# Two hybrid transformer blocks with attention, state-space mixing and feed-forward layers

A Trainium2 kernel in Tile, and a series of changes to it. Each change is traced through the code, then its result is given.

The kernel keeps 512 tokens in four tiles of 128 rows and takes its working pages from `Arena`, which hands out 2048-byte SBUF rings. Weights arrive by DMA into `raw` tiles, and `split` cuts each fp32 value into an fp32r high part, written by ScalarE, and a remainder, written by VectorE; TensorE accumulates three products of these parts in PSUM. `quick` adds a matrix product to `X` by a seven-product block scheme: `X[q][0]` needs products 1 and 2, `X[q][1]` needs 1, 6, 5 and 3, `X[2 + q][1]` needs 1, 6, 7 and 5, and `X[2 + q][0]` needs 1, 6, 7 and 4, whose sign is carried in `W4`. `Forms` prepares the left operands of these products from pairs of pages. The framework orders the engines by the recorded reads and writes of each tile, and slots of a tag are reused when the last access to the older tile is done.

## The inputs

The reference program's inputs, by name, type and shape:

~~~text
x: float32 [1, 512, 1024]
rel_bias: float32 [32, 18]
ln1_g: float32 [1, 1024]
w_in: float32 [1, 1024, 10128]
b_gate: float32 [1, 3072]
w_a: float32 [1, 384, 1024]
pool_w: float32 [1, 4, 256, 256]
pool_scale: float32 [1, 1024]
w_b: float32 [1, 1024, 1024]
ssd_conv_w: float32 [1, 4, 1536]
ssd_conv_b: float32 [1, 1536]
ssd_dt_bias: float32 [1, 16]
ssd_a_log: float32 [1, 16]
ssd_d: float32 [1, 16]
ssd_norm_w: float32 [1, 1024]
w_c: float32 [1, 1024, 1024]
w_o: float32 [1, 1024, 1024]
ln2_g: float32 [1, 1024]
ffn_w_up: float32 [1, 1024, 5632]
ffn_conv_w: float32 [1, 3, 5632]
ffn_conv_b: float32 [1, 5632]
ffn_w_down: float32 [1, 2816, 1024]
final_g: float32 [1024]
attn_norm_2: float32 [2, 1024]
w_in_2: float32 [2, 1024, 7424]
diff_q_norm_2: float32 [2, 64]
diff_k_norm_2: float32 [2, 64]
diff_lam_q1_2: float32 [2, 64]
diff_lam_k1_2: float32 [2, 64]
diff_lam_q2_2: float32 [2, 64]
diff_lam_k2_2: float32 [2, 64]
diff_subln_2: float32 [2, 128]
ret_decay_fwd_2: float32 [2, 4]
ret_decay_bwd_2: float32 [2, 4]
ret_group_norm_2: float32 [2, 512]
gqa_q_norm_2: float32 [2, 64]
gqa_k_norm_2: float32 [2, 64]
w_branch_2: float32 [2, 3, 512, 1024]
w_out_2: float32 [2, 1024, 1024]
mlp_norm_2: float32 [2, 1024]
w_mlp_in_2: float32 [2, 1024, 4096]
w_mlp_out_2: float32 [2, 4096, 1024]
~~~

## The kernel

This version passes the check below. Parts that the changes do not touch are left out, as marked.

~~~python
import math
from contextlib import ExitStack, contextmanager
import numpy as np
import concourse.bass as bass
import concourse.tile as tile
from concourse import mybir
from concourse._compat import with_exitstack
F32 = mybir.dt.float32
F32R = mybir.dt.float32r
AF = mybir.ActivationFunctionType
ALU = mybir.AluOpType
AX = mybir.AxisListType
P = 128
S = 512
D = 1024
NT = S // P
KD = D // P
EPS = 1e-6
MASKED = -1e30
NPAGES = 47
RAWS = 5
HALVES = 6
ZONE = 10
RING = 768
AHEAD = 2
GROUPS = ((128, 1), (512, 4), (2048, 16))
QO, KO, VO, POOLO, ZO, XBCO, DTO, GATEO = 0, 1152, 2304, 3456, 4480, 5504, 7040, 7056
DFF1 = 2816
class Page:
    def __init__(self, arena, i, t):
        self.arena, self.i, self.t = arena, i, t
    def free(self):
        a = self.arena
        a.clock += 1
        assert a.used[self.i]
        a.used[self.i] = False
        a.stamp[self.i] = a.clock
class Arena:
    def __init__(self, pool, n):
        self.rings = [pool.ring(2048, name=f"page{i}") for i in range(n)]
        self.stamp = [0] * n
        self.used = [False] * n
        self.clock = 0
        self.count = 0
    def alloc(self, dt, short=False):
        free = [i for i, u in enumerate(self.used) if not u]
        if not free:
            raise RuntimeError("no page left")
        i = min(free, key=lambda j: ((j < ZONE) != short, self.stamp[j]))
        self.used[i] = True
        self.count += 1
        return Page(self, i, self.rings[i].tile([P, 512], dt, name=f"pg{self.count}"))
class Forms:
    def __init__(self, body):
        self.body, self.raws, self.blocks, self.pages, self.half = body, [], [], [], None
    def add(self, r):
        self.raws.append(r)
        if len(self.raws) == 2:
            self.make(*self.raws)
            self.raws = []
    def make(self, r1, r2):
        B = self.body
        v, c, d = B.nc.vector, slice(0, 256), slice(256, 512)
        s, w = B.pgs(2, True)
        v.tensor_tensor(s.t[:, c], r1.t[:, d], r2.t[:, d], op=ALU.add)
        v.tensor_tensor(r1.t[:, d], r1.t[:, c], r1.t[:, d], op=ALU.subtract)
        v.tensor_tensor(s.t[:, d], s.t[:, c], r1.t[:, c], op=ALU.subtract)
        v.tensor_tensor(w.t[:, c], r2.t[:, c], s.t[:, d], op=ALU.subtract)
        out = []
        for x in (r1, r2, s):
            hi, lo = B.pair(1)
            B.split(hi[0].t, lo[0].t, x.t)
            out.append((hi[0], lo[0]))
            x.free()
        if self.half is None:
            hi, lo = B.pair(1)
            self.half = (hi[0], lo[0])
            h, o = self.half, c
            self.pages += self.half
        else:
            h, o, self.half = self.half, d, None
        B.split(h[0].t[:, o], h[1].t[:, o], w.t[:, c])
        w.free()
        self.pages += [x for y in out for x in y]
        at = lambda pg, sl: tuple(x.t[:, sl] for x in pg)
        self.blocks.append({1: at(out[0], c), 7: at(out[0], d), 2: at(out[1], c), 4: at(out[1], d), 5: at(out[2], c),
                            6: at(out[2], d), 3: at(h, o)})
    def free(self):
        assert not self.raws
        self.body.free(self.pages)
class Body:
    def __init__(self, ctx, tc, I, out):
        self.tc, self.nc, self.I, self.out = tc, tc.nc, I, out
        E = ctx.enter_context
        self.cp = E(tc.tile_pool(name="cp", bufs=1))
        self.wp = E(tc.tile_pool(name="wp", bufs=2))
        self.gp = E(tc.tile_pool(name="gp", bufs=1))
        self.pp = E(tc.tile_pool(name="pp", bufs=4, space=bass.MemoryType.PSUM))
        self.dp = E(tc.tile_pool(name="dp", bufs=1, space=bass.MemoryType.DRAM))
# ... lines 100 to 102 left out
        self.stats = self.cp.tile([P, RING], F32, name="stats")
    def nm(self, s):
        self.uid += 1
        return f"{s}{self.uid}"
    def mm(self):
        return self.pp.tile([P, 512], F32, tag="mm", name=self.nm("mm"), bufs=3)
    def ax(self):
        return self.pp.tile([P, 512], F32, tag="ax", name=self.nm("ax"), bufs=4)
    def po(self):
        return self.pp.tile([P, 512], F32, tag="po", name=self.nm("po"), bufs=1)
    def st(self, n):
        if self.ring + n > RING:
            self.ring = 0
        a = self.ring
        self.ring += n
        return self.stats[:, a:a + n]
    def pg(self):
        return self.arena.alloc(F32)
    def pgs(self, n, short=False):
        return [self.arena.alloc(F32, short) for _ in range(n)]
    def pair(self, n):
        return ([self.arena.alloc(F32R) for _ in range(n)], [self.arena.alloc(F32R) for _ in range(n)])
    def free(self, *xs):
        for x in xs:
            if isinstance(x, (list, tuple)):
                self.free(*x)
            else:
                x.free()
    @contextmanager
    def tmp(self, n=1):
        pages = self.pgs(n, True)
        yield pages[0].t if n == 1 else [p.t for p in pages]
        self.free(pages)
# ... lines 136 to 147 left out
    def pipe(self, n, *stages, order=None):
        for i in range(n + len(stages) - 1):
            for s in order or reversed(range(len(stages))):
                if 0 <= i - s < n:
                    stages[s](i - s)
            yield
    @staticmethod
    def chain(*gens):
        out = []
        for g in gens:
            out.append((yield from g))
        return out
    @staticmethod
    def take(g, n):
        for _ in range(n):
            yield next(g)
    def alone(self, g):
        return self.weave((g, 1))[0]
    def new_u(self):
        mk = lambda s: self.wp.tile([P, NT, KD, P], F32R, tag="U", name=self.nm(s), bufs=2)
        return mk("uh"), mk("ul")
    def gain(self, row):
        n = row.shape[0]
        g = self.pgs((n + 511) // 512)
        for i, p in enumerate(g):
            self.nc.scalar.dma_start(p.t, row[i * 512:(i + 1) * 512].partition_broadcast(P))
        return g
    def const(self, name, shape):
        t = self.cp.tile(shape, F32, name="c_" + name)
        self.nc.scalar.dma_start(t, self.I[name])
        return t
    def raw(self):
        return self.wp.tile([P, 1024], F32, tag="raw", name=self.nm("raw"), bufs=RAWS)
    def halve(self, t, n):
        hi = self.wp.tile([P, 1024], F32R, tag="whi", name=self.nm("whi"), bufs=HALVES)
        lo = self.wp.tile([P, 1024], F32R, tag="wlo", name=self.nm("wlo"), bufs=HALVES)
        m = t.shape[1]
        self.split(hi[:, :m], lo[:, :m], t)
        return [(hi[:, i:i + n], lo[:, i:i + n]) for i in range(0, m, n)]
    def wload(self, fill, kt, n):
        W = []
# ... lines 189 to 194 left out
    def wblk(self, w, k0, kt, c0, n):
        src = w[k0 * P:(k0 + kt) * P, c0:c0 + n].rearrange("(k p) n -> p k n", p=P)
        return self.wload(lambda to, a, b: self.nc.sync.dma_start(to, src[:, a:b]), kt, n)
    def wide(self, w, k0, kt, c0):
        h = kt // 2
        return [x for a in (0, h) for x in self.wblk(w, k0 + a, h, c0, 512)]
    def feat(self, ps, W, cols, rhs, nk):
        mm = self.nc.tensor.matmul
        for k in range(nk):
            hi, lo = W[k]
            uh, ul = rhs(k)
            mm(ps, hi[:, cols], uh, start=k == 0, stop=False)
            mm(ps, hi[:, cols], ul, start=False, stop=False)
            mm(ps, lo[:, cols], uh, start=False, stop=k == nk - 1)
    def tok(self, ps, W, lhs, a=0, b=None):
        mm = self.nc.tensor.matmul
        n = len(W)
        for k in range(a, n if b is None else b):
# ... lines 213 to 217 left out
    def u_feat(self, U, t0=0, t1=NT):
        return lambda k: (U[0][:, t0:t1, k, :], U[1][:, t0:t1, k, :])
    def u_tok(self, U, t):
        return lambda k: (U[0][:, t, k, :], U[1][:, t, k, :])
    def pair_feat(self, Pr):
        return lambda k: (Pr[0][k].t, Pr[1][k].t)
    def split(self, hi, lo, src):
        self.nc.scalar.copy(hi, src)
        self.nc.vector.tensor_tensor(lo, src, hi.bitcast(F32), op=ALU.subtract)
    def turn(self, srcs):
        pt = self.ax()
        for i, s in enumerate(srcs):
            self.nc.tensor.transpose(pt[:, i * P:(i + 1) * P], s, self.ident)
        return pt
    def cols(self, x, c):
        return x[:, c * P:(c + 1) * P]
    def power(self, out, x, n):
        self.nc.gpsimd.tensor_tensor(out, x, self.mhalf[:, :n], op=ALU.pow)
    def rstd(self, ss, n, eps):
        v, r = self.st(n), self.st(n)
        self.nc.vector.tensor_scalar(v, ss, eps, None, op0=ALU.add)
        self.power(r, v, n)
        return r
    def square_sum(self, x, ss):
        with self.tmp() as junk:
            self.nc.scalar.activation(junk, x, AF.Square, scale=1.0 / math.sqrt(D), accum_out=ss)
# ... lines 244 to 253 left out
    def norm_rows(self, x, g, ss=None):
        r = self.row_rstd(x, ss)
        xn = self.pgs(2, True)
        for h in range(2):
            self.nc.vector.scalar_tensor_tensor(xn[h].t, x[h].t, r, g[h].t, op0=ALU.mult, op1=ALU.mult)
        return xn
    def norm_turn(self, xn, U, t):
        for h in range(2):
            ps = self.turn([self.cols(xn[h].t, k) for k in range(4)])
            ps = ps.rearrange("p (k c) -> p k c", c=P)
            self.split(U[0][:, t, 4 * h:4 * h + 4, :], U[1][:, t, 4 * h:4 * h + 4, :], ps)
        self.free(xn)
    def load_x(self, X, t):
        for h in range(2):
            self.nc.sync.dma_start(X[t][h].t, self.I["x"][0, t * P:(t + 1) * P, 512 * h:512 * h + 512])
    def setup(self):
# ... lines 270 to 275 left out
        self.ones = self.cp.tile([P, P], F32, name="ones")
        nc.vector.memset(self.ones, 1.0)
        self.mhalf = self.cp.tile([P, 16], F32, name="mhalf")
        nc.vector.memset(self.mhalf, -0.5)
    def setup2(self):
# ... lines 281 to 290 left out
        c = self.cp.tile([P, 3 * P], F32, name="cols")
# ... lines 292 to 310 left out
        self.pool_rc, self.dtb, self.expA, self.dskip = tiles = [self.cp.tile([P, 16], F32, name=n) for n in ("prc", "dtb", "expA", "dsk")]
# ... lines 312 to 314 left out
        self.dt = self.cp.tile([P, NT, 16], F32, name="dt")
        self.low_r = self.cp.tile([P, P], F32R, name="low_r")
        nc.scalar.copy(self.low_r, self.low)
    def bias_vectors(self):
        nc, I = self.nc, self.I
        rb = self.cp.tile([64, 18], F32, name="relb")
# ... lines 321 to 323 left out
        for g in range(3):
            n = (384, 256, 64)[g]
            with self.tmp(2) as (oh, bv):
# ... lines 327 to 330 left out
                vec = self.dp.tile([6, n], F32, name=f"bvec{g}")
                nc.scalar.dma_start(vec, bv[0:6, :n])
            self.bvec.append(vec)
    def bias_skew(self, g):
        n = self.bvec[g].shape[1]
        for h in range(6):
            d = self.dp.tile([P, n], F32, name=f"skew{6 * g + h}")
            self.nc.sync.dma_start(d, self.bvec[g][h].partition_broadcast(P))
            self.skew.append(d)
    def toeplitz(self, dst, h, np_, n):
        d = self.skew[h]
        w = d.shape[1]
        self.nc.sync.dma_start(dst, bass.AP(tensor=d[:, :].tensor, offset=np_ - 1, ap=[[w - 1, np_], [1, n]]))
    def value_blocks(self, g):
        nc, w = self.nc, self.I["w_in"][0]
        n = 400 if g == 2 else 384
        def fill(h):
            rows = w[512 * h:512 * h + 512].rearrange("(k p) n -> p k n", p=P)
            def load(to, a, b):
                nc.sync.dma_start(to[:, :, :384], rows[:, a:b, VO + 384 * g:VO + 384 * g + 384])
                if g == 2:
                    nc.sync.dma_start(to[:, :, 384:], rows[:, a:b, DTO:DTO + 16])
            return load
        return [x for h in range(2) for x in self.wload(fill(h), 4, n)]
    def attn_proj(self, g, U, Ws=None):
        nc, I = self.nc, self.I
        w = I["w_in"][0]
        R = (1, 4, 16)[g]
        qT, kT = self.pgs(3), self.pgs(3)
        uf = self.u_feat(U)
        V = self.pgs(4)
        def qk():
            for dst, off, sc in ((qT, QO, 0.125), (kT, KO, 1.0)):
                for c0, n in ((0, 256), (256, 128)):
                    W = self.wblk(w, 0, KD, off + 384 * g + c0, n)
# ... lines 366 to 378 left out
        def values():
            W = Ws or self.value_blocks(g)
# ... lines 381 to 391 left out
        if g:
            self.free(V)
            V = self.pgs(4)
# ... lines 395 to 403 left out
    def attn_bias(self, g):
        nc = self.nc
        per = 2 if g == 0 else 4
        B = self.pgs((6 + per - 1) // per)
        if g == 2:
            for b in B:
                nc.gpsimd.memset(b.t, MASKED)
        for h in range(6):
            if g == 0:
# ... lines 413 to 420 left out
    def attn_group(self, g, qkv, o1):
# ... lines 422 to 424 left out
        B = self.attn_bias(g)
        KW = 256 if g == 0 else P
# ... lines 427 to 431 left out
        def scores(t):
            S_ = Sp[t] = self.pgs(len(B), True)
            OG[t] = o1[t] if g == 0 else self.pg()
            og = OG[t].t
            lo = low(t)
            k0 = (t - 1) * P if g == 0 else t * P
            for hs in ((0, 2), (1, 3), (4,), (5,)) if g == 0 else ((0, 2, 4), (1, 3, 5)):
                ps = self.ax()
                for i, h in enumerate(hs):
                    b0 = 64 * (h % 2)
                    nc.tensor.matmul(ps[:, i * KW + lo:(i + 1) * KW],
                                     qT[h // 2].t[b0:b0 + 64, t * P:(t + 1) * P],
                                     kT[h // 2].t[b0:b0 + 64, k0 + lo:k0 + KW], start=True, stop=True)
                for i, h in enumerate(hs):
                    nc.vector.tensor_tensor_reduce(out=at(S_, h, lo, KW), in0=ps[:, i * KW + lo:(i + 1) * KW],
                                                   in1=at(B, h, lo, KW), scale=1.0, scalar=-3e38, op0=ALU.add, op1=ALU.max,
                                                   accum_out=og[:, 384 + h:385 + h])
            nm = self.st(6)
            nc.vector.tensor_scalar(nm, og[:, 384:390], -1.0, None, op0=ALU.mult)
            for h in range(6):
                nc.scalar.activation(at(S_, h, lo, KW), at(S_, h, lo, KW), AF.Exp, bias=nm[:, h:h + 1], accum_out=og[:, 390 + h:391 + h])
        def turn(t):
            js = jobs(t)
            PT[t] = self.pgs((len(js) + 3) // 4, True)
            for i, pt in enumerate(PT[t]):
                part = js[4 * i:4 * i + 4]
                ps = self.turn([at(Sp[t], h, low(t) + b * P, low(t) + b * P + P) for h, b in part])
                n = len(part) * P
                if i % 2:
                    nc.scalar.copy(pt.t[:, :n], ps[:, :n])
# ... lines 462 to 464 left out
        def values(t):
            js = jobs(t)
            nb = len(js) // 6
            po = self.po()
            for i, (h, b) in enumerate(js):
                kb = (t - 1 + (low(t) + b * P) // P) if g == 0 else t
                nc.tensor.matmul(po[:, h * 64:(h + 1) * 64], self.cols(PT[t][i // 4].t, i % 4),
# ... lines 472 to 484 left out
    def attn_merge(self, o1):
# ... lines 486 to 492 left out
        for t in range(NT):
# ... lines 494 to 498 left out
            E = self.st(18)
            f = [E[:, 6 * i:6 * i + 6] for i in range(3)]
            for i in range(3):
                nc.vector.tensor_tensor(f[i], m[i], M, op=ALU.subtract)
            nc.scalar.activation(E, E, AF.Exp)
            for i in range(3):
# ... lines 505 to 508 left out
            hd = lambda x: x[:, :384].rearrange("p (h d) -> p h d", d=64)
            for i, eng in ((0, nc.vector), (1, nc.gpsimd), (2, nc.vector)):
                nc.vector.tensor_tensor(f[i], f[i], den, op=ALU.mult)
                eng.tensor_tensor(hd(v[i]), hd(v[i]), f[i].unsqueeze(2).to_broadcast([P, 6, 64]), op=ALU.mult)
            nc.vector.tensor_tensor(v[0][:, :384], v[0][:, :384], v[2][:, :384], op=ALU.add)
            nc.gpsimd.tensor_tensor(v[0][:, :384], v[0][:, :384], v[1][:, :384], op=ALU.add)
            yield
        self.free(o[1], o[2])
# ... lines 517 to 521 left out
    def gated(self, U, wg, g0, bias, y, wy, kt, acc, first, last, perm=False):
# ... lines 523 to 527 left out
        for i in range(8 + AHEAD):
            if i < 8:
                if i % 2 == 0:
                    Wg = self.wblk(wg, 0, KD, g0 + i * P, 256)
                pg = self.mm()
                self.feat(pg, Wg, slice(i % 2 * P, (i % 2 + 1) * P), uf, KD)
                T[i] = self.pg()
                nc.scalar.activation(T[i].t, pg, AF.Tanh, bias=0.0 if bias is None else bias[:, i:i + 1], scale=0.5)
                yield
            c = i - AHEAD
            if c < 0:
                continue
            o = c * P % nW
            if o == 0:
                if perm:
                    def load(to, a, b):
                        for h in range(2):
                            r = wy[256 * h:256 * h + 256, c * P:c * P + nW].rearrange("(k d) n -> d k n", d=64)
                            nc.sync.dma_start(to[64 * h:64 * h + 64], r[:, a:b])
                    Wy = self.wload(load, kt, nW)
                else:
                    Wy = self.wblk(wy, 0, kt, c * P, nW)
            py = self.mm()
            self.feat(py, Wy, slice(o, o + P), yf, kt)
            t = T.pop(c)
            if first:
                a = self.pg()
                acc.append(a)
                nc.vector.scalar_tensor_tensor(a.t, t.t, 1.0, py, op0=ALU.add, op1=ALU.mult)
            else:
                a = acc[c].t
                nc.vector.scalar_tensor_tensor(t.t, t.t, 1.0, py, op0=ALU.add, op1=ALU.mult)
                (nc.vector if last else nc.gpsimd).tensor_tensor(t.t if last else a, a, t.t, op=ALU.add)
            if last:
                acc[c].free()
                forms.add(t)
            else:
                t.free()
            yield
        self.free(y)
        return forms
    def pool_branch(self, U, yT, lead):
        nc, I = self.nc, self.I
        w = I["w_in"][0]
        uf = self.u_feat(U)
        wp = I["pool_w"][0].rearrange("g (k p) d -> p (g k) d", p=P)
        Wp = self.wload(lambda to, a, b: self.nc.sync.dma_start(to, wp[:, a:b]), 8, 256)
        def mix(g, d):
            df_ = self.pair_feat(d)
            for j in range(2):
                ps = self.mm()
                self.feat(ps, Wp[2 * g:2 * g + 2], slice(j * P, (j + 1) * P), df_, 2)
                h, l = self.pair(1)
                yT[0].append(h[0])
                yT[1].append(l[0])
                sc = self.pscale[:, 2 * g + j:2 * g + j + 1]
                nc.scalar.activation(h[0].t, ps, AF.Copy, scale=sc)
                nc.vector.scalar_tensor_tensor(l[0].t, ps, sc, h[0].t.bitcast(F32), op0=ALU.mult, op1=ALU.subtract)
            self.free(d)
        last = None
        for g in range(4):
            win = 2 << g
            W = self.wblk(w, 0, KD, POOLO + 256 * g, 256)
            d = ([], [])
            for j in range(2):
                ps = self.mm()
                self.feat(ps, W, slice(j * P, (j + 1) * P), uf, KD)
                with self.tmp(3) as (u, b0, b1):
                    nc.scalar.copy(u, ps)
                    cur, m, bufs = u, 1, [b0, b1]
                    while m < win:
                        nxt = bufs.pop(0)
                        bufs.append(nxt)
                        eng = nc.vector if j else nc.gpsimd
                        eng.tensor_tensor(nxt[:, m:], cur[:, m:], cur[:, :S - m], op=ALU.add)
                        eng.tensor_copy(nxt[:, :m], cur[:, :m])
                        cur, m = nxt, 2 * m
                    df = bufs[0]
                    nc.vector.scalar_tensor_tensor(df[:, win:], cur[:, win:], 1.0 / win, u[:, win:], op0=ALU.mult, op1=ALU.subtract)
                    nc.vector.tensor_tensor(cur[:, :win], cur[:, :win], self.pool_rc[:, :win], op=ALU.mult)
                    nc.vector.tensor_tensor(df[:, :win], cur[:, :win], u[:, :win], op=ALU.subtract)
                    h, l = self.pair(1)
                    d[0].append(h[0])
                    d[1].append(l[0])
                    self.split(h[0].t, l[0].t, df)
                yield
            if last is not None:
                mix(*last)
                yield
            last = (g, d)
        yield from lead
        mix(*last)
    def conv(self, dst, ps, wcol, bcol, K):
        nc = self.nc
        nc.scalar.activation(dst, ps, AF.Identity, bias=bcol, scale=wcol(K - 1))
        for k in range(K - 1):
            sh = K - 1 - k
            nc.vector.scalar_tensor_tensor(dst[:, sh:], ps[:, :S - sh], wcol(k), dst[:, sh:], op0=ALU.mult, op1=ALU.add)
    def ssd_proj(self, U):
# ... lines 627 to 631 left out
        for jbs in ((4, 5), (0, 1), (2, 3)):
            pages = []
            for jb in jbs:
                W = self.wblk(w, 0, KD, XBCO + 256 * jb, 256)
                for j in range(2):
                    c = jb * 2 + j
                    ps = self.mm()
                    self.feat(ps, W, slice(j * P, (j + 1) * P), uf, KD)
                    T = self.pg()
                    with self.tmp() as a:
# ... lines 642 to 646 left out
            if jbs[0] == 4:
                BC = pages
# ... lines 649 to 656 left out
    def softplus(self, pd):
        nc = self.nc
        v, e, s, q, p = (self.st(64) for _ in range(5))
        th = lambda x: x.rearrange("p (t h) -> p t h", h=16)
        nc.vector.tensor_tensor(th(v), pd, self.dtb.unsqueeze(1).to_broadcast([P, NT, 16]), op=ALU.add)
        nc.vector.scalar_tensor_tensor(e, v, -1.0, v, op0=ALU.mult, op1=ALU.max)
        nc.scalar.activation(e, e, AF.Exp, scale=-1.0)
        nc.vector.tensor_scalar(s, e, 2.0, None, op0=ALU.add)
        nc.vector.reciprocal(s, s)
# ... lines 666 to 675 left out
    def ssd(self, xs, BC, dt):
        nc = self.nc
        a = self.cp.tile([P, NT, 16], F32, name="ssd_a")
        f = lambda x: x.rearrange("p t h -> p (t h)")
        nc.vector.tensor_tensor(a, dt, self.expA.unsqueeze(1).to_broadcast([P, NT, 16]), op=ALU.mult)
        nc.vector.tensor_scalar(a, a, -1.0, None, op0=ALU.mult)
        ps = self.ax()
        for i, m in enumerate((self.tri, self.low, self.ones)):
            nc.tensor.matmul(ps[:, i * 64:(i + 1) * 64], m, f(a), start=True, stop=True)
        ex = self.cp.tile([P, 3, NT, 16], F32, name="ssd_ex")
# ... lines 686 to 688 left out
        for g in range(2):
            nc.scalar.copy(Bt[g].t, self.turn([self.cols(BC[g].t, t) for t in range(NT)]))
            pt = self.ax()
            for t in range(NT):
                nc.tensor.matmul(self.cols(pt, t), self.cols(BC[g].t, t), self.cols(BC[2 + g].t, t), start=True, stop=True)
            tn = lambda x: x.rearrange("p (t n) -> p t n", n=P)
            nc.vector.tensor_tensor(tn(cb[g].t), tn(pt), self.tri.unsqueeze(1).to_broadcast([P, NT, P]), op=ALU.mult)
            yield
        prev = [None, None]
        b64 = lambda x: x.unsqueeze(2).to_broadcast([P, 8, 64])
        h64 = lambda x: x.rearrange("p (h d) -> p h d", d=64)
        hl = lambda x: x.rearrange("p (h l) -> p h l", l=P)
        X, R, M = {}, {}, {}
        parts = [self.cp.tile([P, NT, 16], F32R, name=f"ssd_a{i}") for i in range(2)]
        self.split(f(parts[0]), f(parts[1]), f(a))
        def start(i):
            c, g = divmod(i, 2)
            X[i] = self.pgs(1, True)[0]
            nc.vector.tensor_tensor(h64(X[i].t), h64(xs[c][g].t), b64(dt[:, c, 8 * g:8 * g + 8]), op=ALU.mult)
            R[i] = [[self.arena.alloc(F32R, True) for _ in range(2)] for _ in range(2)]
            for q in range(2):
                for r, part, eng in zip(R[i][q], parts, (nc.vector, nc.gpsimd)):
                    eng.tensor_tensor(hl(r.t), self.tri.unsqueeze(1).to_broadcast([P, 4, P]),
                                      part[:, c, 8 * g + 4 * q:8 * g + 4 * q + 4].bitcast(F32).unsqueeze(2).to_broadcast([P, 4, P]), op=ALU.mult)
        def decays(i):
            c, g = divmod(i, 2)
            M[i] = self.pgs(2, True)
            for q in range(2):
                pq, m = self.ax(), M[i][q].t
                for j, r in enumerate(R[i][q]):
                    nc.tensor.matmul(pq, self.low_r, r.t, start=j == 0, stop=j == 1)
                nc.scalar.activation(m, pq, AF.Exp)
                nc.vector.tensor_tensor(hl(m), hl(m), self.cols(cb[g].t, c).unsqueeze(1).to_broadcast([P, 4, P]), op=ALU.mult)
            self.free(R[i])
        def outputs(i):
            c, g = divmod(i, 2)
            hs = slice(8 * g, 8 * g + 8)
            y, xd = xs[c][g].t, X[i].t
            py = self.po()
            for h in range(8):
                nc.tensor.matmul(py[:, h * 64:(h + 1) * 64], self.cols(M[i][h // 4].t, h % 4), xd[:, h * 64:(h + 1) * 64], start=True, stop=True)
            self.free(M[i])
            nc.gpsimd.tensor_tensor(h64(y), h64(y), b64(self.dskip[:, hs]), op=ALU.mult)
            nc.vector.tensor_tensor(y, y, py, op=ALU.add)
            if c < NT - 1:
                nc.gpsimd.tensor_tensor(h64(xd), h64(xd), b64(dec[:, c, hs]), op=ALU.mult)
        def states(i):
            c, g = divmod(i, 2)
            hs = slice(8 * g, 8 * g + 8)
            y, xd = xs[c][g].t, X[i].t
            if c > 0:
                po = self.ax()
                nc.tensor.matmul(po, self.cols(BC[2 + g].t, c), prev[g].t, start=True, stop=True)
                with self.tmp() as t1:
                    nc.vector.tensor_tensor(h64(t1), h64(po), b64(ea[:, c, hs]), op=ALU.mult)
                    nc.gpsimd.tensor_tensor(y, y, t1, op=ALU.add)
            if c < NT - 1:
                pst = self.ax()
# ... lines 747 to 750 left out
                else:
                    nc.gpsimd.tensor_tensor(h64(new.t), h64(prev[g].t), b64(cd[:, c, hs]), op=ALU.mult)
                    nc.vector.tensor_tensor(new.t, new.t, pst, op=ALU.add)
                    prev[g].free()
# ... lines 755 to 758 left out
    def ssd_out(self, U, y):
# ... lines 760 to 763 left out
        for g in range(2):
            Ws = self.wide(w, 0, KD, ZO + 512 * g)
            for t in range(NT):
                ps = self.mm()
                self.tok(ps, Ws, self.u_tok(U, t))
                yg = y[t][g].t
                ss = self.st(1)
                with self.tmp() as T:
                    nc.scalar.activation(T, ps, AF.Tanh, scale=0.5)
                    nc.vector.scalar_tensor_tensor(T, T, 1.0, ps, op0=ALU.add, op1=ALU.mult)
                    nc.vector.scalar_tensor_tensor(yg, yg, 0.5, T, op0=ALU.mult, op1=ALU.mult)
                    nc.scalar.activation(T, yg, AF.Square, scale=1.0 / math.sqrt(512), accum_out=ss)
                r = self.rstd(ss, 1, EPS)
                nc.vector.scalar_tensor_tensor(yg, yg, r, nw[g].t, op0=ALU.mult, op1=ALU.mult)
# ... lines 778 to 786 left out
    def quick(self, w, k0, kt, F, X, scale=1.0, rows=None, turn=None):
        nc, Ls = self.nc, F.blocks
        v = w[k0 * P:(k0 + kt) * P, :].rearrange("(i e p) n -> e p i n", e=2, p=P)
        n = kt // 2
        parts = [(a, min(a + 2, n)) for a in range(0, n, 2)]
        def load(e, h, j):
            a, b = parts[j]
            t = self.raw()[:, :(b - a) * 512]
            nc.sync.dma_start(t.rearrange("p (k n) -> p k n", n=512), v[e - 1][:, a:b, 512 * (h - 1):512 * h])
            return t
        def right(ts):
            return [x for t in ts for x in self.halve(t, 512)]
        def combine(out, x, y, op):
            for o, a, b in zip(out, x, y):
                nc.vector.tensor_tensor(o, a, b, op=op)
        def product(i, W, pss, more=False, a=0, b=n):
            mm = nc.tensor.matmul
            for q, ps in enumerate(pss):
                c = slice(q * P, (q + 1) * P)
                for k in range(a, b):
                    hi, lo = W[k]
                    uh, ul = Ls[k][i]
                    mm(ps, uh[:, c], hi, start=not more and k == 0, stop=False, skip_group_check=more)
                    mm(ps, uh[:, c], lo, start=False, stop=False, skip_group_check=more)
                    mm(ps, ul[:, c], hi, start=False, stop=k == n - 1, skip_group_check=more)
        def add(t, h, y):
            x = X[t][h].t
            if scale == 1.0:
                nc.vector.tensor_tensor(x, x, y, op=ALU.add)
            else:
                nc.vector.scalar_tensor_tensor(x, y, scale, x, op0=ALU.mult, op1=ALU.add)
        ss, xn = {}, {}
        def sums(t):
            if rows:
                ss[t] = self.st(2)
                self.square_sum(X[t][1].t, ss[t][:, 1:2])
        js = range(len(parts))
        two = range(2)
        bank = lambda: [self.ax() for _ in two]
        b11 = [load(1, 1, j) for j in js]
        W1 = right(b11)
        a = bank()
        product(1, W1, a, b=n - 1)
        b12 = [load(1, 2, j) for j in js]
        combine(b11, b12, b11, ALU.subtract)
        W5 = right(b11)
        d = bank()
        product(5, W5, d, b=n - 1)
        product(1, W1, a, a=n - 1)
        for q in two:
            add(q, 0, a[q])
        product(5, W5, d, a=n - 1)
        W3 = []
        for j in js:
            t = load(2, 2, j)
            W3 += right([t])
            combine([b11[j]], [t], [b11[j]], ALU.subtract)
            combine([b12[j]], [t], [b12[j]], ALU.subtract)
        for q in two:
            add(2 + q, 1, d[q])
        product(3, W3, d, more=True)
        W6 = right(b11)
        for q in two:
            add(q, 1, d[q])
        product(6, W6, a, more=True)
        b21 = [load(2, 1, j) for j in js]
        W2 = right(b21)
        combine(b21, b21, b11, ALU.subtract)
        for q in two:
            add(q, 1, a[q])
            sums(q)
        e = bank()
        product(2, W2, e)
        W7 = right(b12)
        for q in two:
            add(q, 0, e[q])
            if rows:
                xn[q] = rows(q, ss[q])
        product(7, W7, a, more=True)
        W4 = right(b21)
        for q in two:
            add(2 + q, 1, a[q])
            sums(2 + q)
            if turn:
                turn(q, xn[q])
        product(4, W4, a, more=True)
        for q in two:
            add(2 + q, 0, a[q])
            if rows:
                xn[2 + q] = rows(2 + q, ss[2 + q])
        self.free(F)
        return lambda: [turn(t, xn[t]) for t in (2, 3)] if turn else None
    def block1(self):
        nc, I = self.nc, self.I
        X = [self.pgs(2) for _ in range(NT)]
        self.load_x(X, 0)
        g1 = self.gain(I["ln1_g"][0])
        self.load_x(X, 1)
        self.setup()
        U = self.new_u()
# ... lines 887 to 893 left out
        self.ogd = [self.dp.tile([S, 396], F32, name=f"ogd{i}") for i in range(2)]
        self.vd = [self.dp.tile([S, 384], F32, name=f"vd{i}") for i in range(2)]
# ... lines 896 to 912 left out
        X = [self.pgs(2) for _ in range(NT)]
        for t in range(NT):
            self.load_x(X, t)
        U = self.new_u()
# ... lines 917 to 923 left out
        for ip, (c0, n) in enumerate(pieces):
            G = Forms(self)
            for cb in range(c0, c0 + n, 2):
# ... lines 927 to 930 left out
                for j in range(2):
                    c = cb + j
                    cols = slice(j * P, (j + 1) * P)
                    with self.tmp(3) as (a, v, T):
                        if cb == 0:
                            pss = first[j::2]
                        else:
                            pss = [self.mm(), self.mm()]
                            for W, ps in zip((Wa, Wv), pss):
                                self.feat(ps, W, cols, uf, KD)
                        for x, ps, cc in ((a, pss[0], c), (v, pss[1], 22 + c)):
# ... lines 942 to 952 left out
            def rows(t, ss):
                sf, v, r = self.st(2), self.st(2), self.st(2)
                for h in (1, 0):
                    x = X[t][h].t
                    if h == 0:
                        self.square_sum(x, ss[:, 0:1])
                    nc.vector.tensor_tensor(x, x, fg[h].t, op=ALU.mult)
                    self.square_sum(x, sf[:, h:h + 1])
                nc.vector.scalar_tensor_tensor(v[:, 0:1], ss[:, 0:1], EPS, ss[:, 1:2], op0=ALU.add, op1=ALU.add)
                self.power(r[:, 0:1], v[:, 0:1], 1)
                r1, r2 = r[:, 0:1], r[:, 1:2]
                nc.vector.tensor_tensor(v[:, 1:2], sf[:, 0:1], sf[:, 1:2], op=ALU.add)
                nc.vector.tensor_scalar(v[:, 1:2], v[:, 1:2], r1, r1, op0=ALU.mult, op1=ALU.mult)
                nc.vector.tensor_scalar(v[:, 1:2], v[:, 1:2], EPS, None, op0=ALU.add)
                self.power(r2, v[:, 1:2], 1)
                nc.vector.tensor_tensor(r2, r2, r1, op=ALU.mult)
                xn = self.pgs(2, True)
                for h in range(2):
                    nc.vector.scalar_tensor_tensor(xn[h].t, X[t][h].t, r2, gn[h].t, op0=ALU.mult, op1=ALU.mult)
                for h in range(2):
                    x = X[t][h].t
                    nc.scalar.activation(x, x, AF.Copy, scale=r1)
                    nc.sync.dma_start(self.hd[t * P:(t + 1) * P, 512 * h:512 * h + 512], x)
                return xn
# ... lines 977 to 979 left out
    def first_feat(self, Ws, U, tail):
        pss = [self.mm(), self.mm(), self.mm(), self.po()]
        for t0, t1 in ((0, 2), (2, 4)):
            for i, ps in enumerate(pss):
                self.feat(ps[:, t0 * P:t1 * P], Ws[i // 2], slice(i % 2 * P, (i % 2 + 1) * P), self.u_feat(U, t0, t1), KD)
            if t0 == 0:
                tail()
        return pss
    def setup_b2(self):
        self.rope_r = self.const("k_rope_ret", [P, NT, 2, 64])
        self.steps = self.const("k_steps", [P, 8])
        self.rope_p = self.const("k_rope_par", [P, NT, 2, 8])
        self.rope_a = self.const("k_rope_axi", [P, NT, 2, 2, 16])
    def head_gain(self, row, scale, tag):
        n = row.shape[0]
        g = self.cp.tile([P, n], F32, tag=tag, name=self.nm("hg"), bufs=1)
        self.nc.scalar.dma_start(g, row.partition_broadcast(P))
        if scale != 1.0:
            self.nc.vector.tensor_scalar(g, g, scale, None, op0=ALU.mult)
        return g
    def proj_tok(self, l, U, c0, n, fn):
        w = self.I["w_in_2"][l]
        W = self.wide(w, 0, KD, c0) if n == 512 else self.wblk(w, 0, KD, c0, n)
        for t in range(NT):
            ps = self.mm()
            self.tok(ps[:, :n], W, self.u_tok(U, t))
            fn(t, ps[:, :n])
            yield
    def keep(self, pages, then=None):
        def fn(t, ps):
            pages.append(self.pg())
            self.nc.scalar.copy(pages[t].t, ps)
            if then is not None:
                then(t)
# ... lines 1014 to 1026 left out
    def rotate(self, o1, o2, x1, x2, cos, sin, nh, w):
# ... lines 1028 to 1030 left out
        with self.tmp((3 + per) // per) as pages:
# ... lines 1032 to 1038 left out
            nc.gpsimd.tensor_tensor(o2, c, d, op=ALU.add)
    def to_feat(self, xs, n, scale=1.0, keep=False):
        out = []
        for c in range(n):
# ... lines 1043 to 1064 left out
    def score(self, ps, q, k):
        self.nc.tensor.matmul(ps, q, k[0].t, start=True, stop=False)
        self.nc.tensor.matmul(ps, q, k[1].t, start=False, stop=True)
# ... lines 1068 to 1080 left out
    def diff_proj(self, l, U, tail):
        nc, I = self.nc, self.I
        li = 0.8 - 0.6 * math.exp(-0.3 * l)
        nlam = self.cp.tile([P, 1], F32, tag="nlam", name=self.nm("nlam"), bufs=1)
# ... lines 1085 to 1098 left out
            def then(t):
                xv = self.head_norm(pages[t].t, 8, gain)
                cs = lambda i: self.rope_p[:, t, i, :].unsqueeze(1).to_broadcast([P, 8, 8])
                self.rotate(xv[:, :, 0:8], xv[:, :, 8:16], xv[:, :, 0:8], xv[:, :, 8:16], cs(0), cs(1), 8, 8)
# ... lines 1103 to 1115 left out
        def prepare(h):
            parts[h] = [(self.query_parts(qT[h].t, m), self.key_parts(kT[h].t, m)) for m in range(2)]
            self.free(qT[h], kT[h])
# ... lines 1119 to 1139 left out
        def turn(i):
            w = W[i][0].t
            nc.scalar.copy(w, self.turn([self.cols(w, kt) for kt in range(NT)]))
# ... lines 1143 to 1158 left out
        def result(i):
            h, qt = divmod(i, NT)
            if qt == NT - 1:
                self.to_pair(x[h], aT)
        yield from self.pipe(4 * NT, scores, turn, values, result, order=(0, 3, 2, 1))
        self.free(V)
    def ret_proj(self, l, U):
        nc, I = self.nc, self.I
        dec = self.cp.tile([P, 8], F32, tag="dec", name=self.nm("dec"), bufs=1)
# ... lines 1168 to 1172 left out
            def then(t):
                v = pages[t].t.rearrange("p (h d) -> p h d", d=P)
                cs = lambda i: self.rope_r[:, t, i, :].unsqueeze(1).to_broadcast([P, 4, 64])
                self.rotate(v[:, :, :64], v[:, :, 64:], v[:, :, :64], v[:, :, 64:], cs(0), cs(1), 4, 64)
# ... lines 1177 to 1181 left out
        GG = self.gain(I["ret_group_norm_2"][l])
        gg = GG[0].t
        nc.vector.tensor_scalar(gg, gg, 0.5, None, op0=ALU.mult)
        def rgate(t, ps):
            sr.append(self.pg())
            T = sr[t].t
# ... lines 1188 to 1193 left out
    def ret_attn(self, qT, kT, xk, V, sr, dec, rT):
# ... lines 1195 to 1197 left out
        ze = self.cp.tile([P, 4, 8], F32, tag="ze", name=self.nm("ze"), bufs=1)
# ... lines 1199 to 1206 left out
        def decays(i):
            h, c = divmod(i, 2)
            if c:
                return
            d = self.pgs(1, True)[0]
            Dm[h] = d
            d = d.t[:, :384]
            with self.tmp() as d2:
                d2 = d2[:, :384]
                nc.vector.tensor_scalar(d, dist.t[:, :384], 0.0, dec[:, h:h + 1], op0=ALU.max, op1=ALU.mult)
                nc.vector.tensor_scalar(d2, dist.t[:, :384], 0.0, dec[:, 4 + h:5 + h], op0=ALU.min, op1=ALU.mult)
                nc.gpsimd.tensor_tensor(d, d, d2, op=ALU.add)
            nc.scalar.activation(d, d, AF.Exp)
            for j, src in enumerate((qT[h], kT[h])):
                hi, lo = parts[h, j] = [self.arena.alloc(F32R, True) for _ in range(2)]
                self.split(hi.t, lo.t, src.t)
            kT[h].free()
# ... lines 1224 to 1241 left out
        def wait(i):
            pass
# ... lines 1244 to 1284 left out
        def result(i):
            h, c = divmod(i, 2)
            if c:
                self.to_pair(x[h], rT)
        yield from self.pipe(8, decays, scores, wait, values, across, result)
        self.free(V, sr, dist, xk)
    def gqa_proj(self, l, U):
# ... lines 1292 to 1301 left out
        def qthen(t):
            xv = self.head_norm(xq[t].t, 8, gq)
            Y = self.pg()
# ... lines 1305 to 1358 left out
        def wait(i):
            pass
# ... lines 1361 to 1389 left out
    def layer(self, l, U, tail, last):
# ... lines 1391 to 1401 left out
        H = [self.pgs(2) for _ in range(NT)]
# ... lines 1403 to 1405 left out
        U = self.new_u()
# ... lines 1407 to 1412 left out
        for ip in range(4):
            G = Forms(self)
            for cb in range(0, 8, 2):
# ... lines 1416 to 1418 left out
                elif not first:
                    W = block(cb)
# ... lines 1421 to 1437 left out
        def rows(t, ss):
            dst = self.out[0] if last else self.hd
            for h in range(2):
                nc.sync.dma_start(dst[t * P:(t + 1) * P, 512 * h:512 * h + 512], H[t][h].t)
            return None if last else self.norm_rows(H[t], gn, ss)
# ... lines 1443 to 1445 left out
    def run(self):
        self.hd = self.dp.tile([S, D], F32, name="hd")
        U, tail = self.block1()
        self.setup_b2()
        U, tail = self.layer(0, U, tail, False)
        self.layer(1, U, tail, True)
@with_exitstack
def two_blocks_kernel(ctx: ExitStack, tc: tile.TileContext, I, out):
    Body(ctx, tc, I, out).run()
def _bucket(dist):
    nf = np.maximum(dist, 1).astype(np.float32)
    large = 16 + (np.log(nf / np.float32(16)) / np.float32(math.log(2048 / 16)) * np.float32(16)).astype(np.int32)
    return np.where(dist < 16, dist, np.minimum(large, 31))
def _rope(pos, dim, theta):
    inv = (np.float32(theta) ** (-np.arange(0, dim, 2, dtype=np.float32) / np.float32(dim))).astype(np.float32)
    ang = pos.astype(np.float32)[:, None] * inv[None, :]
    return np.stack([np.cos(ang), np.sin(ang)], 1).astype(np.float32)
# ... lines 1463 to 1493 left out
_OUTS = [((1, 512, 1024), 'float32')]
def kernel(**inputs):
# ... lines 1496 to 1500 left out
    for name, a in list(inputs.items()) + list(_constants().items()):
        a = np.ascontiguousarray(a)
        arrays[f"in_{name}_dram"] = a
        I[name] = nc.dram_tensor(f"in_{name}_dram", a.shape, mybir.dt.from_np(a.dtype), kind="ExternalInput").ap()
    outs = []
    for i, (shape, dtype) in enumerate(_OUTS):
        dt = mybir.dt.from_np(np.dtype(dtype))
        outs.append(nc.dram_tensor(f"out_{i}_dram", shape, dt, kind="ExternalOutput").ap())
# ... lines 1509 to 1513 left out
~~~

## The check

Each version is built for the chip and then run in the instruction-level simulator with its race detector on. The run must end, and the outputs must be finite and agree with the reference within bounds. A version can fail by a data race (a PSUM bank conflict among them), a semaphore race, a deadlock, NaN or inf, wrong values, a read of memory that it has not written, or a refusal by the build. The simulator fills memory that was never written with NaN and refuses most reads of bytes that still belong to an earlier tile. Tile gives a tile its slot at its first write; tiles of one tag take their slots in the order in which the code first writes them, while other ready work may be reordered; a deadlock over slots is found when the kernel is built.

## Change 1, to the kernel above

~~~diff
--- before.py
+++ after.py
@@ -18,8 +18,8 @@
 EPS = 1e-6
 MASKED = -1e30
 NPAGES = 47
-RAWS = 5
-HALVES = 6
+RAWS = 7
+HALVES = 5
 ZONE = 10
 RING = 768
 AHEAD = 2
@@ -550,6 +550,8 @@
             py = self.mm()
             self.feat(py, Wy, slice(o, o + P), yf, kt)
             t = T.pop(c)
+            if c == 7:
+                self.free(y)
             if first:
                 a = self.pg()
                 acc.append(a)
@@ -564,7 +566,6 @@
             else:
                 t.free()
             yield
-        self.free(y)
         return forms
     def pool_branch(self, U, yT, lead):
         nc, I = self.nc, self.I
@@ -827,42 +828,43 @@
         W1 = right(b11)
         a = bank()
         product(1, W1, a, b=n - 1)
+        W2 = right([load(2, 1, j) for j in js])
+        e = [self.mm() for _ in two]
+        product(2, W2, e, b=n - 1)
         b12 = [load(1, 2, j) for j in js]
         combine(b11, b12, b11, ALU.subtract)
         W5 = right(b11)
         d = bank()
         product(5, W5, d, b=n - 1)
         product(1, W1, a, a=n - 1)
-        for q in two:
-            add(q, 0, a[q])
+        product(2, W2, e, a=n - 1)
         product(5, W5, d, a=n - 1)
+        for x in (a, e):
+            for q in two:
+                add(q, 0, x[q])
+        W6 = []
         W3 = []
         for j in js:
             t = load(2, 2, j)
+            combine([b11[j]], [t], [b11[j]], ALU.subtract)
+            W6 += right([b11[j]])
+            combine([b12[j]], [t], [b12[j]], ALU.subtract)
             W3 += right([t])
-            combine([b11[j]], [t], [b11[j]], ALU.subtract)
-            combine([b12[j]], [t], [b12[j]], ALU.subtract)
+        product(6, W6, a, more=True)
         for q in two:
             add(2 + q, 1, d[q])
         product(3, W3, d, more=True)
-        W6 = right(b11)
+        for q in two:
+            add(q, 1, a[q])
+        W7 = right(b12)
         for q in two:
             add(q, 1, d[q])
-        product(6, W6, a, more=True)
-        b21 = [load(2, 1, j) for j in js]
-        W2 = right(b21)
-        combine(b21, b21, b11, ALU.subtract)
-        for q in two:
-            add(q, 1, a[q])
             sums(q)
-        e = bank()
-        product(2, W2, e)
-        W7 = right(b12)
-        for q in two:
-            add(q, 0, e[q])
             if rows:
                 xn[q] = rows(q, ss[q])
         product(7, W7, a, more=True)
+        b21 = [load(2, 1, j) for j in js]
+        combine(b21, b21, b11, ALU.subtract)
         W4 = right(b21)
         for q in two:
             add(2 + q, 1, a[q])
~~~

The change sets `RAWS` to 7 and `HALVES` to 5, frees `y` inside the last step of `gated`, and in `quick` computes product 2 early into `mm` banks, with product 6 before product 3 and block (2,1) loaded twice. Two things are to be checked: whether five `whi`/`wlo` slots suffice wherever halves are live together, and whether each `add` reads `a` and `d` holding exactly the products it needs.

With `kt` of 8, `n` is 4, `parts` has two entries, and each `right` over them writes two `whi` and two `wlo` tiles, each holding two values of `k`. `W1`, `W2` and `W5` are six tiles per tag. When the sixth is written, the calls with `b=n - 1` for products 1 and 2 have already issued `k` 0 to 2, so the first tiles of `W1` and `W2` have no later reader and the sixth takes such a slot. Inside the loop `W6` and `W3` make four tiles, and every product over `W1`, `W2` and `W5` stands before it. Products 6 and 3 stand before `W7`, and product 7 before `W4`, so five slots suffice in `quick`. The two added `raw` tiles take as much SBUF as the `whi` and the `wlo` tile given up. In `gated`, the `feat` for `c` of 7 is the last to read `y` and stands before the new `self.free(y)`.

`for x in (a, e):` adds product 1 and product 2 to `X[q][0]`, and no later line adds `e`. `add(2 + q, 1, d[q])` reads product 5 alone, before product 3 joins it. `X[q][1]` takes `a` with products 1 and 6, then `d` with 5 and 3, all before `rows`. Product 7, then product 4 from the reloaded block (2,1) less `b11`, join `a` for the remaining quarters. Each sum holds exactly the products it needs.

Verdict: it passes the check.

Result: the version passed the check.

## Change 2, to the kernel above

~~~diff
--- before.py
+++ after.py
@@ -550,6 +550,8 @@
             py = self.mm()
             self.feat(py, Wy, slice(o, o + P), yf, kt)
             t = T.pop(c)
+            if c == 7:
+                self.free(y)
             if first:
                 a = self.pg()
                 acc.append(a)
@@ -564,7 +566,6 @@
             else:
                 t.free()
             yield
-        self.free(y)
         return forms
     def pool_branch(self, U, yT, lead):
         nc, I = self.nc, self.I
@@ -827,42 +828,42 @@
         W1 = right(b11)
         a = bank()
         product(1, W1, a, b=n - 1)
+        W2 = right([load(2, 1, j) for j in js])
+        e = [self.mm() for _ in two]
+        product(2, W2, e, b=n - 1)
+        product(1, W1, a, a=n - 1)
+        product(2, W2, e, a=n - 1)
         b12 = [load(1, 2, j) for j in js]
         combine(b11, b12, b11, ALU.subtract)
         W5 = right(b11)
         d = bank()
-        product(5, W5, d, b=n - 1)
-        product(1, W1, a, a=n - 1)
+        product(5, W5, d)
         for q in two:
             add(q, 0, a[q])
-        product(5, W5, d, a=n - 1)
-        W3 = []
+        W6, W3 = [], []
         for j in js:
             t = load(2, 2, j)
+            combine([b11[j]], [t], [b11[j]], ALU.subtract)
+            W6 += right([b11[j]])
+            combine([b12[j]], [t], [b12[j]], ALU.subtract)
             W3 += right([t])
-            combine([b11[j]], [t], [b11[j]], ALU.subtract)
-            combine([b12[j]], [t], [b12[j]], ALU.subtract)
+        for q in two:
+            add(q, 0, e[q])
+        product(6, W6, a, more=True)
         for q in two:
             add(2 + q, 1, d[q])
         product(3, W3, d, more=True)
-        W6 = right(b11)
+        for q in two:
+            add(q, 1, a[q])
+        W7 = right(b12)
         for q in two:
             add(q, 1, d[q])
-        product(6, W6, a, more=True)
-        b21 = [load(2, 1, j) for j in js]
-        W2 = right(b21)
-        combine(b21, b21, b11, ALU.subtract)
-        for q in two:
-            add(q, 1, a[q])
             sums(q)
-        e = bank()
-        product(2, W2, e)
-        W7 = right(b12)
-        for q in two:
-            add(q, 0, e[q])
             if rows:
                 xn[q] = rows(q, ss[q])
         product(7, W7, a, more=True)
+        b21 = [load(2, 1, j) for j in js]
+        combine(b21, b21, b11, ALU.subtract)
         W4 = right(b21)
         for q in two:
             add(2 + q, 1, a[q])
~~~

The change frees `y` at `c == 7` in `gated` and reorders `quick`, so that product 2 runs early into `mm` banks, product 6 precedes product 3, and block (2,1) is loaded again for `W4`. Two things are to be checked: whether five `raw` slots can serve the new order of loads without a circular wait, and whether each quarter of `X` receives its products exactly once before `rows` reads it.

With two parts, `b11` takes two of the five `raw` slots and the first load of block (2,1) two more. The first `b12` tile takes the fifth. The second needs a slot back, and the tiles of block (2,1) are read only by `split` for `W2`, which needs four of six halves together with `W1`; they are released without any later line. In the loop `b11` and `b12` hold four slots and `t` the fifth. The next `t` waits for the two `combine` calls and `right([t])` of the same iteration, all written before it. At the reload, `b12` has been read by `W7`, so four raws are live. No wait points forward.

`X[q][0]` receives `a` as product 1 and, after the loop, `e` as product 2. `X[q][1]` receives `a` after product 6, then `d` after product 3. All four adds precede `rows(q, ss[q])`. `X[2 + q][1]` takes `d` as product 5 and `a` after product 7; `X[2 + q][0]` takes `a` after product 4. Every quarter gets its terms once. In `gated`, the `feat` for `c` of 7 is the last to read `y` and stands before the new `self.free(y)`.

Verdict: it passes the check.

Result: the version passed the check.

## Change 3, on top of change 1

~~~diff
--- before.py
+++ after.py
@@ -831,14 +831,13 @@
         W2 = right([load(2, 1, j) for j in js])
         e = [self.mm() for _ in two]
         product(2, W2, e, b=n - 1)
+        product(1, W1, a, a=n - 1)
+        product(2, W2, e, a=n - 1)
         b12 = [load(1, 2, j) for j in js]
         combine(b11, b12, b11, ALU.subtract)
         W5 = right(b11)
         d = bank()
-        product(5, W5, d, b=n - 1)
-        product(1, W1, a, a=n - 1)
-        product(2, W2, e, a=n - 1)
-        product(5, W5, d, a=n - 1)
+        product(5, W5, d)
         for x in (a, e):
             for q in two:
                 add(q, 0, x[q])
@@ -850,6 +849,8 @@
             W6 += right([b11[j]])
             combine([b12[j]], [t], [b12[j]], ALU.subtract)
             W3 += right([t])
+        for q in two:
+            add(q, 0, e[q])
         product(6, W6, a, more=True)
         for q in two:
             add(2 + q, 1, d[q])
~~~

The change finishes products 1 and 2 in `quick` before `b12` is loaded, issues product 5 as one call, and places an `add` of `e` after the loop that builds `W6` and `W3`. Two things are to be checked: whether the halves of `W5` find `whi`/`wlo` slots released by earlier products, and whether product 2 in `e` enters `X[q][0]` exactly once.

`W1` and `W2` write two `whi` and two `wlo` tiles each when `kt` is 8. The calls with `a=n - 1` for products 1 and 2 now stand before `b12` is loaded, so none of their four tiles per tag has a reader after `W5 = right(b11)`. The first tile of `W5` takes the fifth slot and the second takes one that `W1` gives back. The slots hold.

`e` is a pair of `mm` banks that product 2 fills with `k` 0 to 2 and then `k` 3. The loop `for x in (a, e):`, kept from the version it starts from, runs `add(q, 0, x[q])` on both banks, so `X[q][0]` then holds product 1 plus product 2. No line writes `e` after that. Behind the loop over `js` the new `add(q, 0, e[q])` reads the same banks again. `add` accumulates into `x` rather than replacing it, so `X[q][0]` becomes product 1 plus twice product 2.

Both reads are ordered and legal, so nothing is refused. Token tiles 0 and 1, columns 0 to 511, go on to `rows` with the surplus term.

Verdict: it gives wrong values.

Result: the version gave wrong values.

~~~text
output 0 (1, 512, 1024): relative error 1.200e+00 (under 2e-2 is asked for); farthest at (0, 148, 126): -27.436180114746094 for 8.093521118164062
~~~

## Change 4, on top of change 2

~~~diff
--- before.py
+++ after.py
@@ -18,8 +18,8 @@
 EPS = 1e-6
 MASKED = -1e30
 NPAGES = 47
-RAWS = 5
-HALVES = 6
+RAWS = 7
+HALVES = 5
 ZONE = 10
 RING = 768
 AHEAD = 2
@@ -60,12 +60,12 @@
             self.raws = []
     def make(self, r1, r2):
         B = self.body
-        v, c, d = B.nc.vector, slice(0, 256), slice(256, 512)
+        g, v, c, d = B.nc.gpsimd, B.nc.vector, slice(0, 256), slice(256, 512)
         s, w = B.pgs(2, True)
-        v.tensor_tensor(s.t[:, c], r1.t[:, d], r2.t[:, d], op=ALU.add)
+        g.tensor_tensor(s.t[:, c], r1.t[:, d], r2.t[:, d], op=ALU.add)
+        g.tensor_tensor(s.t[:, d], s.t[:, c], r1.t[:, c], op=ALU.subtract)
+        g.tensor_tensor(w.t[:, c], r2.t[:, c], s.t[:, d], op=ALU.subtract)
         v.tensor_tensor(r1.t[:, d], r1.t[:, c], r1.t[:, d], op=ALU.subtract)
-        v.tensor_tensor(s.t[:, d], s.t[:, c], r1.t[:, c], op=ALU.subtract)
-        v.tensor_tensor(w.t[:, c], r2.t[:, c], s.t[:, d], op=ALU.subtract)
         out = []
         for x in (r1, r2, s):
             hi, lo = B.pair(1)
~~~

The change sets `RAWS` to 7 and `HALVES` to 5, and in `Forms.make` moves three of the four `tensor_tensor` calls to GpSimd, ahead of the Vector subtraction that overwrites half of `r1`. Two things are to be checked: whether every GpSimd operation reads the values of `r1`, `r2` and `s` that its form needs, and whether five `whi`/`wlo` slots suffice for all halves live together.

The first GpSimd call reads `r1.t[:, d]` and `r2.t[:, d]`, the second `s.t[:, c]` and `r1.t[:, c]`, the third `r2.t[:, c]` and `s.t[:, d]`. The Vector subtraction is traced after all three and writes only `r1.t[:, d]`, so the one conflicting access, the first call's read, is recorded ahead of the write and the write waits for it. The chain through `s` stays on the same partitions. `split` of `r1`, `r2`, `s` and `w` follows every writer, so the forms carry the intended values.

With two parts per block, `W1` and `W2` fill four halves per tag. Products 1 and 2 are issued completely before `W5`, whose two tiles take the fifth slot and one that `W1` returns. Product 5 is issued before the loop, where `W6` and `W3` need four. Products 6 and 3 precede `W7`, and product 7 precedes `W4`, so two tiles suffice there. Each slot wait is for matmuls written earlier, so five slots serve `quick`. Seven `raw` slots exceed the five that its loads need, and the two added tiles take as much SBUF as the `whi` and the `wlo` tile given up.

Verdict: it passes the check.

Result: the version passed the check.

## Change 5, on top of change 2

~~~diff
--- before.py
+++ after.py
@@ -18,8 +18,8 @@
 EPS = 1e-6
 MASKED = -1e30
 NPAGES = 47
-RAWS = 5
-HALVES = 6
+RAWS = 7
+HALVES = 5
 ZONE = 10
 RING = 768
 AHEAD = 2
@@ -708,9 +708,11 @@
             nc.vector.tensor_tensor(h64(X[i].t), h64(xs[c][g].t), b64(dt[:, c, 8 * g:8 * g + 8]), op=ALU.mult)
             R[i] = [[self.arena.alloc(F32R, True) for _ in range(2)] for _ in range(2)]
             for q in range(2):
-                for r, part, eng in zip(R[i][q], parts, (nc.vector, nc.gpsimd)):
-                    eng.tensor_tensor(hl(r.t), self.tri.unsqueeze(1).to_broadcast([P, 4, P]),
-                                      part[:, c, 8 * g + 4 * q:8 * g + 4 * q + 4].bitcast(F32).unsqueeze(2).to_broadcast([P, 4, P]), op=ALU.mult)
+                h0 = 8 * g + 4 * q
+                hi, lo = [x[:, c, h0:h0 + 4].bitcast(F32) for x in parts]
+                nc.vector.tensor_tensor(hl(R[i][q][0].t), self.tri.unsqueeze(1).to_broadcast([P, 4, P]), hi.unsqueeze(2).to_broadcast([P, 4, P]), op=ALU.mult)
+                for h in range(4):
+                    nc.scalar.activation(self.cols(R[i][q][1].t, h), self.tri, AF.Copy, scale=lo[:, h:h + 1])
         def decays(i):
             c, g = divmod(i, 2)
             M[i] = self.pgs(2, True)
@@ -847,8 +849,6 @@
             W6 += right([b11[j]])
             combine([b12[j]], [t], [b12[j]], ALU.subtract)
             W3 += right([t])
-        for q in two:
-            add(q, 0, e[q])
         product(6, W6, a, more=True)
         for q in two:
             add(2 + q, 1, d[q])
~~~

The change sets `RAWS` to 7 and `HALVES` to 5, builds the low part of `R` in `ssd` with four scaled ScalarE copies, and takes out the `add` of `e` after the loop in `quick`. Two things are to be checked: whether each copy scales `self.tri` by the right head's column of `lo`, and whether product 2 in `e` enters `X[q][0]` exactly once.

`hl(r.t)` views a page as four blocks of 128 columns, and `self.cols(R[i][q][1].t, h)` selects block `h`. `lo` is `parts[1]` at chunk `c`, heads `h0` to `h0 + 3` with `h0 = 8 * g + 4 * q`, so `lo[:, h:h + 1]` is one value per partition for that block's head. ScalarE computes `self.tri` times it, the same product the broadcast multiply formed, and the four blocks cover all 512 columns that `decays` reads. This place holds.

In the version it starts from, `quick` adds `a` to `X[q][0]` after product 5 and `e` to it after the loop. The diff takes out the second pair of lines. `e` is still taken from `mm` and filled by product 2, but no remaining line reads it: the later adds use `a` or `d`, and neither bank ever receives product 2.

`X[q][0]` therefore enters `rows` with product 1 alone, where the block needs products 1 and 2. An unread PSUM bank breaks no rule of the build, so the missing term goes into `X` and everything computed from it.

Verdict: it gives wrong values.

Result: the version gave wrong values.

~~~text
output 0 (1, 512, 1024): relative error 1.121e+00 (under 2e-2 is asked for); farthest at (0, 130, 988): -11.04464340209961 for 18.340129852294922
~~~

## Change 6, to the kernel above

~~~diff
--- before.py
+++ after.py
@@ -60,12 +60,12 @@
             self.raws = []
     def make(self, r1, r2):
         B = self.body
-        v, c, d = B.nc.vector, slice(0, 256), slice(256, 512)
+        g, v, c, d = B.nc.gpsimd, B.nc.vector, slice(0, 256), slice(256, 512)
         s, w = B.pgs(2, True)
-        v.tensor_tensor(s.t[:, c], r1.t[:, d], r2.t[:, d], op=ALU.add)
+        g.tensor_tensor(s.t[:, c], r1.t[:, d], r2.t[:, d], op=ALU.add)
+        g.tensor_tensor(s.t[:, d], s.t[:, c], r1.t[:, c], op=ALU.subtract)
+        g.tensor_tensor(w.t[:, c], r2.t[:, c], s.t[:, d], op=ALU.subtract)
         v.tensor_tensor(r1.t[:, d], r1.t[:, c], r1.t[:, d], op=ALU.subtract)
-        v.tensor_tensor(s.t[:, d], s.t[:, c], r1.t[:, c], op=ALU.subtract)
-        v.tensor_tensor(w.t[:, c], r2.t[:, c], s.t[:, d], op=ALU.subtract)
         out = []
         for x in (r1, r2, s):
             hi, lo = B.pair(1)
~~~

The change moves three of the four `tensor_tensor` calls in `Forms.make` from the Vector engine to GpSimd and issues the Vector subtraction into `r1.t[:, d]` last. Two things are to be checked: whether the sum in `s.t[:, c]` reads `r1.t[:, d]` before that subtraction overwrites it, and whether every operand given to GpSimd lies in SBUF and is complete when read.

The first GpSimd call adds `r1.t[:, d]` and `r2.t[:, d]` into `s.t[:, c]`. The next two read `r1.t[:, c]`, `r2.t[:, c]` and halves of `s`, none of which the Vector engine writes here. The subtraction into `r1.t[:, d]` comes fourth in the code. The framework has by then recorded GpSimd's read of those columns, so the Vector write waits for it although the engines differ. The sum sees the old half.

`s`, `w`, `r1` and `r2` are all arena pages, and `load_x` fills such pages by DMA. The Trainium skill's page on PSUM states that neither DMA nor GpSimd can reach PSUM, so pages that take a DMA lie in SBUF. In `gated`, `t.t` is written by a Vector add before `forms.add(t)`, which the first call waits for. Each later GpSimd call reads the half of `s` that its predecessor wrote on the same partitions, under a recorded dependency. The `split` calls come after the four operations and wait for them, so all seven left operands are complete.

Verdict: it passes the check.

Result: the version passed the check.

## Change 7, on top of change 4

~~~diff
--- before.py
+++ after.py
@@ -550,8 +550,6 @@
             py = self.mm()
             self.feat(py, Wy, slice(o, o + P), yf, kt)
             t = T.pop(c)
-            if c == 7:
-                self.free(y)
             if first:
                 a = self.pg()
                 acc.append(a)
@@ -566,6 +564,7 @@
             else:
                 t.free()
             yield
+        self.free(y)
         return forms
     def pool_branch(self, U, yT, lead):
         nc, I = self.nc, self.I
@@ -853,12 +852,21 @@
         for q in two:
             add(2 + q, 1, d[q])
         product(3, W3, d, more=True)
+        W6 = right(b11)
+        for q in two:
+            add(q, 1, d[q])
+        product(6, W6, a, more=True)
+        b21 = [load(2, 1, j) for j in js]
+        W2 = right(b21)
+        combine(b21, b21, b11, ALU.subtract)
         for q in two:
             add(q, 1, a[q])
+            sums(q)
+        e = bank()
+        product(2, W2, e)
         W7 = right(b12)
         for q in two:
-            add(q, 1, d[q])
-            sums(q)
+            add(q, 0, e[q])
             if rows:
                 xn[q] = rows(q, ss[q])
         product(7, W7, a, more=True)
~~~

The change returns `self.free(y)` to the end of `gated` and, after product 3 in `quick`, inserts steps that build `W6` and `W2`, run products 6 and 2, and add `e` from `bank()`. Two things are to be checked: whether `a` holds product 6 exactly once when it is added to `X[q][1]`, and whether product 2 enters `X[q][0]` exactly once over the whole function.

`a` holds product 1 when `product(6, W6, a, more=True)` from the version it starts from adds product 6 after the loop. The inserted lines build `W6` again from `b11`, which no line has changed since, and issue the same call a second time. `more=True` makes every matmul `start=False`, and the Trainium skill's page on PSUM states that such a matmul adds where the bits are set. `a` becomes product 1 plus twice product 6, and nothing refuses the second call, which has the same form as the first. `add(q, 1, a[q])` then writes the surplus into `X[q][1]`, and `a` carries it on into `X[2 + q][1]` and `X[2 + q][0]`.

Product 2 first sits in the `mm` banks, and `add(q, 0, e[q])` after the loop puts it into `X[q][0]`. Then `e = bank()` takes two `ax` banks, `product(2, W2, e)` computes it again from the reloaded block, and the second `add(q, 0, e[q])` doubles it. This fault is met after the first, since `a` is added before the new `e` is filled. All four quarters of `X` are wrong.

Verdict: it gives wrong values.

Result: the version gave wrong values.

~~~text
output 0 (1, 512, 1024): relative error 2.400e+00 (under 2e-2 is asked for); farthest at (0, 164, 778): -51.223411560058594 for 9.184995651245117
~~~
